# A change to a kernel

A Trainium2 kernel in Tile. Each change is traced through the code before it is run; then its result is given, and at the end why.

## The inputs

From the reference program:

~~~python
D_MODEL = 1024
BATCH = 1
SEQ = 512
DEPTH = 2
CHUNK = 64
N_META = 16
N_HEADS_A = 8
HEAD_DIM = 64
D_A = N_HEADS_A * HEAD_DIM
N_IDX_HEADS = 8
IDX_DIM = HEAD_DIM
TOPK_MAX = 256
POOL_WINDOWS = (2, 4, 8, 16)
N_POOL_GROUPS = len(POOL_WINDOWS)
D_B = D_MODEL // 2
POOL_GROUP_DIM = D_B // N_POOL_GROUPS
Q_BLOCK = 128
ROPE_THETA = 10000.0
EPS = 1e-6
NEG_INF = -1e30
IN_WIDTHS = (D_A, HEAD_DIM, HEAD_DIM, D_A, D_B, D_B, N_IDX_HEADS * IDX_DIM, IDX_DIM, N_IDX_HEADS, 2 * D_MODEL)
D_IN = sum(IN_WIDTHS)
kernel_name = 'hybrid_dsa_pool_gated_block'
_drawn_inputs = setup_inputs
def setup_inputs(seed: int = 0) -> dict:
    key = jax.random.key(seed)
    ks = jax.random.split(key, 12)
    def nrm(k, shape, scale):
        return scale * jax.random.normal(k, shape, jnp.float32)
    return {
        'x': nrm(ks[0], (BATCH, SEQ, D_MODEL), 1.0),
        'meta_tokens': nrm(ks[1], (N_META, D_MODEL), 1.0),
        'norm_gain': 1.0 + nrm(ks[2], (DEPTH, D_MODEL), 0.05),
        'w_in': nrm(ks[3], (DEPTH, D_MODEL, D_IN), D_MODEL ** -0.5),
        'q_norm_gain': 1.0 + nrm(ks[4], (DEPTH, HEAD_DIM), 0.05),
        'k_norm_gain': 1.0 + nrm(ks[5], (DEPTH, HEAD_DIM), 0.05),
        'pool_w': nrm(ks[6], (DEPTH, N_POOL_GROUPS, POOL_GROUP_DIM, POOL_GROUP_DIM), POOL_GROUP_DIM ** -0.5),
        'pool_b': nrm(ks[7], (DEPTH, D_B), 0.02),
        'pool_scale': 1.0 + nrm(ks[8], (DEPTH, D_B), 0.1),
        'w_branch_a': nrm(ks[9], (DEPTH, D_A, D_MODEL), D_A ** -0.5),
        'w_branch_b': nrm(ks[10], (DEPTH, D_B, D_MODEL), D_B ** -0.5),
        'w_out': nrm(ks[11], (DEPTH, D_MODEL, D_MODEL), D_MODEL ** -0.5),
    }
def setup_inputs(seed=0):
    import zlib
    import numpy as np
    out = dict(_drawn_inputs(seed))
    spreads = {}
    factors = {'q_norm_gain': 8.0, 'k_norm_gain': 8.0, 'pool_b': 6.016}
    for name, (base, spread) in spreads.items():
        noise = np.random.default_rng([zlib.crc32(name.encode()), seed]).standard_normal(out[name].shape)
        drawn = base * np.exp(spread * noise) if base else spread * noise
        out[name] = jnp.asarray(drawn.astype(out[name].dtype))
    for name, factor in factors.items():
        out[name] = (out[name] * factor).astype(out[name].dtype)
    return out
~~~

## The kernel

This version passes the check below. Parts that the changes do not touch are left out, as marked.

~~~python
from collections import deque
from contextlib import ExitStack
import concourse.bass as bass
import concourse.tile as tile
from concourse import mybir
from concourse._compat import with_exitstack
F32 = mybir.dt.float32
F32R = mybir.dt.float32r
# ... lines 9 to 15 stand in the diff
NM = 16
NH = 8
HD = 64
EPS = 1e-6
BIG = 1e30
TAKEN = -3e38
# ... lines 22 to 51 stand in the diff
        chunks += [[(w_rows(w_a[l], c, 512), 0)] for c in (0, 512)]
        chunks += [[(w_rows(w_out[l], c, 256), 0)] for c in (0, 256, 512, 768)]
    W = {"load": 0, "prep": 0, "use": 0}
# ... lines 55 to 69 left out
    def w_prep_enqueue():
# ... lines 71 to 79 left out
        def step(s):
            r = raws[c][s]
            a, b = s * kt // 2, (s + 1) * kt // 2
            act.copy(hi[:, a:b], r)
            dve.tensor_sub(lo[:, a:b], r, f(hi[:, a:b]))
            if s == 1:
                del raws[c]
# ... lines 87 to 95 stand in the diff
        w_prep_enqueue()
        return w
    pend = deque()
    fill = deque()
    count = [0]
    rate = [1]
    def later(fn, n=2):
        pend.append((count[0] + n, fn))
    def pump(n=1):
        for _ in range(n):
            while fill:
                try:
                    next(fill[0])
# ... lines 109 to 116 stand in the diff
        for p in due:
# ... lines 118 to 169 stand in the diff
        gk = tmp.tile([128, 64], F32, tag="gk", name="gk", bufs=1)
        gp.tensor_scalar(gk, gains[:, 1, l], -0.125, None, op0=OP.mult)
        gq = gains[:, 0, l]
        def bc(g):
            return g[:, None, :].to_broadcast([128, 5, 64])
# ... lines 175 to 186 stand in the diff
    HT = {}
    def norm_half(l, hf, rstd):
        a, n = (0, HB) if hf == 0 else (HB, T - HB)
        rb = bank("a")
        for t in ((0, 1, 2) if hf == 0 else (3, 4)):
            s, m = TOK[t]
            pe.transpose(rb[:, s - a:s - a + m], rstd[:m, t:t + 1].to_broadcast([m, 128]), ident[:m, :m])
        hi = one.tile([128, KT, n], F32R, tag=f"h{hf}hi", name=f"h{hf}hi")
        lo = one.tile([128, KT, n], F32R, tag=f"h{hf}lo", name=f"h{hf}lo")
        HT[hf] = (hi, lo)
        for k in range(KT):
            t = tmp.tile([128, HB], F32, tag="tt", name="t", bufs=6)
            dve.scalar_tensor_tensor(t[:, :n], res[:, k, a:a + n], parT[:, l * 8 + k:l * 8 + k + 1], rb[:, :n],
                                     op0=OP.mult, op1=OP.mult)
            act.copy(hi[:, k], t[:, :n])
            (gp if k % 2 else dve).tensor_sub(lo[:, k], t[:, :n], f(hi[:, k]))
    def tok_group(t, w):
        s, m = TOK[t]
        hf = 0 if t <= 2 else 1
        o = s - hf * HB
        hi, lo = HT[hf]
        ps = bank("d")
        for k in range(KT):
            for j, (h, ww) in enumerate(((hi, w[0]), (hi, w[1]), (lo, w[0]))):
                pe.matmul(ps[:m, :256], h[:, k, o:o + m], ww[:, k, :], start=k == 0 and j == 0,
                          stop=k == KT - 1 and j == 2)
        return ps
    def dense(w, mt_, hf, o, n, rhs, kt=KT):
        ps = bank("d")
        hi, lo = rhs
        wh, wl = w
        for k in range(kt):
            lh, ll = wh[:, k, mt_ * 128:(mt_ + 1) * 128], wl[:, k, mt_ * 128:(mt_ + 1) * 128]
            for j, (a, b) in enumerate(((lh, hi), (lh, lo), (ll, hi))):
                pe.matmul(ps[:, :n], a, b[:, k, o:o + n], start=k == 0 and j == 0, stop=k == kt - 1 and j == 2)
        return ps
    def swapped(ap, h):
        return ap.rearrange("p (h a d) -> p h a d", h=h, a=2)[:, :, ::-1, :]
    def kv_post(l, t, ps):
        s, m = TOK[t]
        p2 = ps[:m, :256].rearrange("p (g c) -> p g c", g=2)[:, :, 0:64]
        sq = tmp.tile([128, 64], F32, tag="tt", name="sq", bufs=6)
        ss = small(1, "ss")
        act.activation(sq[:m], ps[:m, 0:64], AF.Square, accum_out=ss[:m])
        rk = small(1, "rk")
        inv_rms(rk[:m], ss[:m], HD)
# ... lines 233 to 260 stand in the diff
        p3 = ps[:m, :256].rearrange("p (h d) -> p h d", h=4)
        t1 = tmp.tile([128, HB], F32, tag="tt", name="t1", bufs=6)
        t2 = tmp.tile([128, HB], F32, tag="tt", name="t2", bufs=6)
        v1 = t1[:m, :256].rearrange("p (h d) -> p h d", h=4)
        if normed:
            sq = tmp.tile([128, HB], F32, tag="tt", name="sq", bufs=6)
            act.activation(sq[:m, :256], ps[:m, :256], AF.Square)
            ss = small(4, "ss4")
            dve.tensor_reduce(ss[:m], sq[:m, :256].rearrange("p (h d) -> p h d", h=4), axis=AX.X, op=OP.add)
            rq = small(4, "rq")
# ... lines 271 to 277 stand in the diff
        gp.tensor_tensor(t1[:m, :256], t1[:m, :256], t2[:m, :256], op=OP.add)
        if normed:
            dve.tensor_tensor(v1, v1, rq[:m, :, None].to_broadcast([m, 4, 64]), op=OP.mult)
        qs = tmp.tile([128, 4, 128], F32R, tag="P", name="qs", bufs=3)
# ... lines 282 to 302 stand in the diff
                SC[i] = tmp.tile([128, n], F32, tag=f"sc{i}", name=f"sc{i}", bufs=1)
                dve.tensor_scalar(SC[i], r[:, :n], wsg[:, i, 0:1], 0.0, op0=OP.mult, op1=OP.add)
            else:
                dve.scalar_tensor_tensor(SC[i], r[:, :n], wsg[:, i, h:h + 1], SC[i], op0=OP.mult, op1=OP.add)
            yield
        if g == 1:
            dve.memset(SC[i][0:64, n - 64:n], -BIG)
    def topk_steps(tiles):
        for rnd in range(16):
# ... lines 312 to 321 stand in the diff
            dve.tensor_scalar(SC[i], SC[i], TAKEN, BIG, op0=OP.not_equal, op1=OP.mult)
            if i == 0:
                dve.memset(SC[0][0:64, n - 64:n], BIG)
# ... lines 325 to 416 stand in the diff
            tp = bank("d" if k % 2 else "a")
            for t in ts_:
                s, m = TOK[t]
# ... lines 420 to 454 stand in the diff
                    dst = qm[:, 4 * g:4 * g + 4, :]
                else:
# ... lines 457 to 468 stand in the diff
            for mi in range(2):
                j = 2 * c + mi
                for hf, a, n, o in halves:
                    ps = dense(w, mi, hf, o, n, HT[hf])
                    th = tmp.tile([128, HB], F32, tag="tt", name="th", bufs=6)
# ... lines 474 to 479 stand in the diff
        mlo = one.tile([128, 4, T], F32R, tag="Alo", name="mlo")
        def mix(j, u, pj, l=l, pw=pw, sb=sb, mhi=mhi, mlo=mlo, halves=halves):
            for hf, a, n, o in halves:
                ps = bank("a")
                pe.matmul(ps[:, :n], pw[:, j, :], pj[:, 16 + a:16 + a + n], start=True, stop=True)
                b = parT[:, 16 + 4 * l + j:17 + 4 * l + j]
                s = psc[:, 4 * l + j:4 * l + j + 1]
                d = sb[:, j, a:a + n]
                dve.scalar_tensor_tensor(d, ps[:, :n], b, d, op0=OP.add, op1=OP.mult)
# ... lines 489 to 499 stand in the diff
                    act.copy(u[:, 16 + a:16 + a + n], ps[:, :n])
                    group_done()
                cur, spare = u, None
# ... lines 503 to 509 stand in the diff
                wnd = float(2 << j)
# ... lines 511 to 517 stand in the diff
            for mi in range(2):
                j = j0 + mi
                if dst is None:
                    ta[j] = tmp.tile([128, T], F32, tag="B", name="ta", bufs=9)
                for hf, a, n, o in halves:
                    ps = dense(w, mi, hf, o, n, HT[hf])
# ... lines 524 to 548 stand in the diff
            w = chunk()
            for mi in range(4):
                j = 4 * c + mi
                for hf, a, n, o in halves:
                    ps = dense(w, mi, hf, a, n, (mhi, mlo), kt=4)
                    d = zb[:, j, a:a + n]
# ... lines 555 to 569 stand in the diff
            Z[hf] = (one.tile([128, KT, nn], F32R, tag=f"h{hf}hi", name=f"z{hf}hi"),
                     one.tile([128, KT, nn], F32R, tag=f"h{hf}lo", name=f"z{hf}lo"))
        for c in range(2):
            w = chunk()
            for mi in range(4):
                j = 4 * c + mi
                for hf, a, n, o in halves:
                    ps = dense(w, mi, hf, a, n, (ahi, alo), kt=4)
                    d = ta[j][:, a:a + n]
                    dve.scalar_tensor_tensor(d, d, 1.0, ps[:, :n], op0=OP.add, op1=OP.mult)
                    dve.tensor_add(d, d, zb[:, j, a:a + n])
                    act.copy(Z[hf][0][:, j, o:o + n], d)
# ... lines 582 to 608 stand in the diff
                    pe.matmul(sp[:m, t:t + 1], sq[:, s:s + m], ones, start=True, stop=True)
# ... lines 610 to 616 stand in the diff
                for t in range(1, 5):
                    s, m = TOK[t]
                    hf = 0 if t <= 2 else 1
                    o = s - hf * HB
                    tp = bank("a")
                    for b in range(2):
                        pe.transpose(tp[:, b * 128:(b + 1) * 128], res[:, 2 * c + b, s:s + 128], ident)
                    rt = tmp.tile([128, HB], F32, tag="tt", name="rt", bufs=6)
                    act.copy(rt[:, :256], tp[:, :256])
                    hi, lo = Z[hf]
                    ps = bank("d")
                    for k in range(KT):
                        for jj, (h, ww) in enumerate(((hi, w[0]), (hi, w[1]), (lo, w[0]))):
                            pe.matmul(ps[:, :256], h[:, k, o:o + m], ww[:, k, :], start=k == 0 and jj == 0,
                                      stop=k == KT - 1 and jj == 2)
                    ot = tmp.tile([128, HB], F32, tag="tt", name="ot", bufs=6)
# ... lines 633 to 640 stand in the diff
    0x3dcccccd, 0x3d99940d, 0x3d6655c2, 0x3d2cba15, 0x3d0186e3, 0x3cc2434f, 0x3c91ad39, 0x3c5a7bf2,
    0x3c23d70a, 0x3bf5b9b0, 0x3bb8449c, 0x3b8a2e77, 0x3b4f3e38, 0x3b1b690d, 0x3ae91528, 0x3aaec98e,
    0x3a83126f, 0x3a44948c, 0x3a136a16, 0x39dd1725, 0x39a5cb60, 0x3978a815, 0x393a7753, 0x390bd472]
def _tables():
    import numpy as np
    inv = np.array(_INV_FREQ, np.uint32).view(np.float32)
    ang = (np.arange(T, dtype=np.float32)[:, None] * inv[None, :]).astype(np.float64)
# ... lines 648 to 661 stand in the diff
    import concourse.bacc as bacc
# ... lines 663 to 669 stand in the diff
    args.append(nc.dram_tensor("out_0_dram", _OUT, F32, kind="ExternalOutput").ap())
    with tile.TileContext(nc) as tc:
        tile_block(tc, *args)
    r = run_bass_kernel_spmd(nc, [arrays], core_ids=[0])
    return r.results[0]["out_0_dram"]
~~~

## The check

Each version is built for the chip and then run in the instruction-level simulator with its race detector on. The run must end, and the outputs must be finite and agree with the reference within bounds. A version can fail by a data race, a semaphore race, a deadlock, NaN or inf, wrong values, a read of memory that it has not written, or a refusal by the build. The simulator fills memory that was never written with NaN and refuses most reads of bytes that still belong to an earlier tile. Tile gives a tile its slot at its first write; tiles of one tag take their slots in the order in which the code first writes them, while other ready work may be reordered; a deadlock over slots is found when the kernel is built. The race detector takes semaphore waits and drains, with what follows from them, as order. Queue order serves between TensorE's matmuls and transposes, except in the row-tile case below; on another engine it does not order a compute instruction's write after an earlier compute instruction's read, whatever the distance. It also counts as data races, when nothing orders them, two engines on one PSUM bank and 32-partition quadrant, reads included; two matmuls from different row tiles of one tiling mode into one bank and quadrant; and two Pool instructions in which different Q7 cores both read or both write the same 16 partitions, the cores being counted from each operand's start partition. A wait on an engine's compute instruction covers its earlier compute instructions. Most reads of SBUF or PSUM bytes last written under another tensor's name are refused, padding included.

## Change 1, to the kernel above

~~~diff
--- before.py
+++ after.py
@@ -9,7 +9,8 @@
 AF = mybir.ActivationFunctionType
 OP = mybir.AluOpType
 AX = mybir.AxisListType
-MANUAL = True
+def mark(label):
+    pass
 D = 1024
 KT = D // 128
 T = 528
@@ -22,30 +23,35 @@
 IDX_SCALE = (NH ** -0.5) * (HD ** -0.5)
 TOK = [(0, 16), (16, 128), (144, 128), (272, 128), (400, 128)]
 HB = 272
+NCOL = 968
+LB = 6
+LAG = 1
+R_TOPK = 1.0
+S_TOPK = 2
+R_ATT = 1.15
 NK = [144, 272, 400, 528]
 KPARTS = [[(0, 272)], [(0, 272)], [(0, 400)], [(0, 272), (272, 256)]]
 @with_exitstack
-def tile_block(ctx: ExitStack, tc: tile.TileContext, x, meta, norm_g, w_in, qn_g, kn_g, pool_w, pool_b, pool_s,
-               w_a, w_b, w_out, c_tab, out):
+def tile_block(ctx: ExitStack, tc: tile.TileContext, x, meta, w_in, pool_w, w_a, w_b, w_out, rows, hgain, c_tab, out):
     nc = tc.nc
     pe, act, dve, gp = nc.tensor, nc.scalar, nc.vector, nc.gpsimd
     one = ctx.enter_context(tc.tile_pool(name="one", bufs=1))
     wpool = ctx.enter_context(tc.tile_pool(name="wpool", bufs=2))
     tmp = ctx.enter_context(tc.tile_pool(name="tmp", bufs=2))
     psum = ctx.enter_context(tc.tile_pool(name="psum", bufs=4, space=bass.MemoryType.PSUM))
-    if MANUAL:
-        ctx.enter_context(tc.manual_schedule())
+    ctx.enter_context(tc.manual_schedule(engines={mybir.EngineType.PE}))
     def f(ap):
         return ap.bitcast(F32)
-    def bank(tag):
-        return psum.tile([128, 512], F32, tag=tag, name=tag)
+    BANKS = {"d": 3, "a": 4, "v": 1}
+    def bank(tag, dt=F32):
+        return psum.tile([128, 512], dt, tag=tag, name=tag, bufs=BANKS[tag])
     def w_rows(w, c0, cols):
         return w.rearrange("(k p) e -> p k e", p=128)[:, :, c0:c0 + cols]
     chunks = []
     for l in range(2):
         wi = w_rows(w_in[l], 0, w_in.shape[2])
         chunks.append([(wi[:, :, 512:640], 0), (wi[:, :, 2688:2816], 128)])
-        order = [2176, 2432, 0, 256, 1664, 1920, 1152, 1408, 3784, 640, 896, 4040, 4296, 4552]
+        order = [2176, 2432, 1664, 1920, 1408, 1152, 0, 640, 896, 256, 3784, 4040, 4296, 4552]
         chunks += [[(wi[:, :, c:c + 256], 0)] for c in order]
         chunks += [[(w_rows(w_b[l], c, 512), 0)] for c in (0, 512)]
         chunks += [[(wi[:, :, c:c + 256], 0)] for c in (2760, 3016, 3272, 3528)]
@@ -87,9 +93,11 @@
                 w_load()
         prep_q.append(lambda: step(0))
         prep_q.append(lambda: step(1))
-    def chunk():
+    def flush_prep():
         while prep_q:
             prep_q.popleft()()
+    def chunk():
+        flush_prep()
         c = W["use"]
         W["use"] += 1
         w = ready.pop(c)
@@ -109,8 +117,17 @@
                     break
                 except StopIteration:
                     fill.popleft()
+    credit = [0.0]
+    anchors = deque()
+    def last_dve():
+        for ins in reversed(nc.cur_bb.bb.instructions):
+            if ins.engine == mybir.EngineType.DVE:
+                return ins
     def group_done():
         count[0] += 1
+        anchors.append(last_dve())
+        if len(anchors) > LAG + 1:
+            anchors.popleft()
         if prep_q:
             prep_q.popleft()()
         due = [p for p in pend if p[0] <= count[0]]
@@ -118,52 +135,61 @@
             pend.remove(p)
         for p in due:
             p[1]()
-        pump(rate[0])
+        credit[0] += rate[0]
+        n = int(credit[0])
+        credit[0] -= n
+        pump(n)
     def flush():
         while pend:
             pend.popleft()[1]()
     def drain():
         while fill:
             pump()
-    consts = one.tile([128, 832], F32, name="consts")
+    warm = one.tile([128, 1], F32, name="warm")
+    ones = one.tile([128, 1], F32, name="ones")
+    dve.memset(ones, 1.0)
+    act.activation(warm, ones, AF.Exp)
+    consts = one.tile([128, NCOL], F32, name="consts")
     par = one.tile([32, 128], F32, name="par")
     gains = one.tile([128, 2, 2, 64], F32, name="gains")
     xt = one.tile([128, 4, D], F32, tag="C", name="xt")
     mt = one.tile([16, D], F32, tag="Alo", name="mt")
-    nc.scalar.dma_start(mt, meta)
+    dma = nc.sync.dma_start
+    dma(mt, meta)
+    dma(consts[:, :328], c_tab[:, :328])
     for t in range(2):
-        nc.scalar.dma_start(xt[:, t, :], x[0, t * 128:(t + 1) * 128, :])
-    nc.sync.dma_start(consts[:, :128], c_tab[:, :128])
+        dma(xt[:, t, :], x[0, t * 128:(t + 1) * 128, :])
+    dma(par, rows)
     w_load()
     for t in range(2, 4):
-        nc.scalar.dma_start(xt[:, t, :], x[0, t * 128:(t + 1) * 128, :])
-    gp.dma_start(par[0:16], norm_g.rearrange("l (k p) -> (l k) p", p=128))
-    gp.dma_start(par[16:24], pool_b.rearrange("l (k p) -> (l k) p", p=128))
-    gp.dma_start(par[24:32], pool_s.rearrange("l (k p) -> (l k) p", p=128))
-    gp.dma_start(consts[:, 128:], c_tab[:, 128:])
-    gp.dma_start(gains[:, 0], bass.AP(tensor=qn_g.tensor, offset=qn_g.offset, ap=[[0, 128], [64, 2], [1, 64]]))
-    gp.dma_start(gains[:, 1], bass.AP(tensor=kn_g.tensor, offset=kn_g.offset, ap=[[0, 128], [64, 2], [1, 64]]))
+        dma(xt[:, t, :], x[0, t * 128:(t + 1) * 128, :])
+    dma(consts[:, 328:], c_tab[:, 328:])
+    dma(gains, bass.AP(tensor=hgain.tensor, offset=hgain.offset, ap=[[0, 128], [128, 2], [64, 2], [1, 64]]))
     w_load()
     ident = consts[:, 0:128]
-    ctab = consts[:, 128:448].rearrange("p (t d) -> p t d", t=5)
-    stab = consts[:, 448:768].rearrange("p (t d) -> p t d", t=5)
-    rect = consts[:, 768:832].rearrange("p (g c) -> p g c", g=4)
-    ones = one.tile([128, 1], F32, name="ones")
-    dve.memset(ones, 1.0)
+    rect = consts[:, 128:192].rearrange("p (g c) -> p g c", g=4)
+    repl = consts[:16, 192:320]
+    hmask = consts[:, 320:328]
+    ctab = consts[:, 328:648].rearrange("p (t d) -> p t d", t=5)
+    stab = consts[:, 648:968].rearrange("p (t d) -> p t d", t=5)
+    identr = one.tile([128, 128], F32R, name="identr")
+    act.copy(identr, ident)
     mhalf = one.tile([128, 1], F32, name="mhalf")
     dve.memset(mhalf, -0.5)
     parT = one.tile([128, 32], F32, name="parT")
     psc = one.tile([128, 8], F32, name="psc")
     res = one.tile([128, KT, T], F32, name="res")
-    KK = one.tile([128, 4, T], F32R, name="KK")
+    KK = one.tile([128, 2, T], F32R, name="KK")
+    KI = {}
     V = one.tile([128, 4, 64], F32, name="V")
     VM = one.tile([16, 64], F32, name="VM")
     wab = one.tile([128, 4, NH], F32, name="wab")
     wsg = one.tile([128, 4, NH], F32, name="wsg")
     Cq = one.tile([128, 5, 64], F32, name="Cq")
     Sq = one.tile([128, 5, 64], F32, name="Sq")
-    CK = one.tile([128, 5, 2, 64], F32, name="CK")
-    SK = one.tile([128, 5, 2, 64], F32, name="SK")
+    Ck = one.tile([128, 5, 64], F32, name="Ck")
+    Sk = one.tile([128, 5, 64], F32, name="Sk")
+    BV = one.tile([128, 4, 2, 64], F32, name="BV")
     def small(n, name):
         return tmp.tile([128, n], F32, tag=f"sm{n}", name=name, bufs=6)
     def tables(l):
@@ -175,12 +201,9 @@
         def sw(g):
             return g.rearrange("p (a d) -> p a d", a=2)[:, None, ::-1, :].to_broadcast([128, 5, 2, 32])
         s4 = stab.rearrange("p t (a d) -> p t a d", a=2)
-        gp.tensor_tensor(CK[:, :, 0, :], ctab, bc(gk), op=OP.mult)
-        gp.tensor_tensor(SK[:, :, 0, :].rearrange("p t (a d) -> p t a d", a=2), s4, sw(gk), op=OP.mult)
-        gp.tensor_copy(CK[:, :, 1, :], ctab)
-        gp.tensor_copy(SK[:, :, 1, :], stab)
-        gp.tensor_tensor(Cq, ctab, bc(gq), op=OP.mult)
-        gp.tensor_tensor(Sq.rearrange("p t (a d) -> p t a d", a=2), s4, sw(gq), op=OP.mult)
+        for tab, g, w in ((Ck, gk, Sk), (Cq, gq, Sq)):
+            gp.tensor_tensor(tab, ctab, bc(g), op=OP.mult)
+            gp.tensor_tensor(w.rearrange("p t (a d) -> p t a d", a=2), s4, sw(g), op=OP.mult)
     def inv_rms(o, i, n):
         gp.tensor_scalar(o, i, 1.0 / n, EPS, op0=OP.mult, op1=OP.add)
         gp.tensor_tensor(o, o, mhalf[:o.shape[0], :1].to_broadcast(list(o.shape)), op=OP.pow)
@@ -233,28 +256,37 @@
         t1 = tmp.tile([128, HB], F32, tag="tt", name="t1", bufs=6)
         t2 = tmp.tile([128, HB], F32, tag="tt", name="t2", bufs=6)
         v1 = t1[:m, :128].rearrange("p (g d) -> p g d", g=2)
-        dve.tensor_tensor(v1, p2, CK[:m, t], op=OP.mult)
-        dve.tensor_tensor(t2[:m, :128].rearrange("p (g a d) -> p g a d", g=2, a=2),
-                          p2.rearrange("p g (a d) -> p g a d", a=2)[:, :, ::-1, :],
-                          SK[:m, t].rearrange("p g (a d) -> p g a d", a=2), op=OP.mult)
+        for g, (C, S) in enumerate(((Ck, Sk), (ctab, stab))):
+            dve.tensor_tensor(v1[:, g], p2[:, g], C[:m, t], op=OP.mult)
+            dve.tensor_tensor(t2[:m, 64 * g:64 * g + 64].rearrange("p (a d) -> p a d", a=2),
+                              p2[:, g].rearrange("p (a d) -> p a d", a=2)[:, ::-1, :],
+                              S[:m, t].rearrange("p (a d) -> p a d", a=2), op=OP.mult)
         if t:
-            act.copy(V[:, t - 1, :], ps[:, 64:128])
+            act.activation(V[:, t - 1, :], ps[:, 64:128], AF.Copy, scale=0.5)
             act.activation(wab[:, t - 1], ps[:, 192:200], AF.Abs, scale=IDX_SCALE)
             act.activation(wsg[:, t - 1], ps[:, 192:200], AF.Sign)
         else:
-            act.copy(VM, ps[:m, 64:128])
+            act.activation(VM, ps[:m, 64:128], AF.Copy, scale=0.5)
+            def meta_values():
+                rp = bank("a")
+                pe.matmul(rp[:, :64], repl, VM, start=True, stop=True)
+                for h in range(NH):
+                    dve.tensor_scalar(BV[:, h // 2, h % 2, :], rp[:, :64], hmask[:, h:h + 1], None, op0=OP.mult)
+            later(meta_values, 3)
         dve.tensor_add(t1[:m, :128], t1[:m, :128], t2[:m, :128])
         dve.tensor_scalar(t1[:m, :64], t1[:m, :64], rk[:m], None, op0=OP.mult)
         ks = tmp.tile([128, 4, 128], F32R, tag="P", name="ks", bufs=3)
         k4 = ks[:m].rearrange("p (g a) (b d) -> p g a b d", g=2, b=2)
         b1 = v1[:, :, None, :].to_broadcast([m, 2, 2, 64])
-        dve.tensor_copy(k4[:, :, 0], b1)
+        act.copy(k4[:, :, 0], b1)
         dve.tensor_sub(k4[:, :, 1], b1, f(k4[:, :, 0]))
         def trans():
-            tp = bank("a")
+            tp = bank("a", F32R)
             for j in range(4):
-                pe.transpose(tp[:, j * 128:j * 128 + m], f(ks[:m, j, :]), ident[:m, :m])
-            act.copy(KK[:, :, s:s + m], tp.rearrange("p (j c) -> p j c", j=4)[:, :, :m])
+                pe.transpose(tp[:, j * 128:j * 128 + m], ks[:m, j, :], identr[:m, :m])
+            t4 = f(tp).rearrange("p (g j c) -> p g j c", g=2, j=2)
+            act.copy(KK[:, :, s:s + m], t4[:, 0, :, :m])
+            act.copy(KI[0][:, :, s:s + m], t4[:, 1, :, :m])
         later(trans)
     def q_post(t, ps, normed, dst):
         s, m = TOK[t]
@@ -271,7 +303,7 @@
             inv_rms(rq[:m], ss[:m], HD)
             C, S = Cq[:m, t], Sq[:m, t]
         else:
-            C, S = CK[:m, t, 1], SK[:m, t, 1]
+            C, S = ctab[:m, t], stab[:m, t]
         dve.tensor_tensor(v1, p3, C[:, None, :].to_broadcast([m, 4, 64]), op=OP.mult)
         dve.tensor_tensor(t2[:m, :256].rearrange("p (h a d) -> p h a d", h=4, a=2), swapped(ps[:m, :256], 4),
                           S.rearrange("p (a d) -> p a d", a=2)[:, None, :, :].to_broadcast([m, 4, 2, 32]), op=OP.mult)
@@ -282,21 +314,21 @@
         act.copy(qs[:m, :, 0:64], v1)
         dve.tensor_sub(qs[:m, :, 64:128], v1, f(qs[:m, :, 0:64]))
         def trans():
-            tp = bank("a")
+            tp = bank("a", F32R)
             for h in range(4):
-                pe.transpose(tp[:, h * 128:h * 128 + m], f(qs[:m, h, :]), ident[:m, :m])
-            act.copy(dst, tp.rearrange("p (h c) -> p h c", h=4)[:, :, :m])
+                pe.transpose(tp[:, h * 128:h * 128 + m], qs[:m, h, :], identr[:m, :m])
+            act.copy(dst, f(tp).rearrange("p (h c) -> p h c", h=4)[:, :, :m])
         later(trans)
     SC = {}
     def index_steps(i, g, qS):
         n = NK[i]
         for hh in range(4):
             h = 4 * g + hh
-            r = tmp.tile([128, 544], F32, tag="L", name="r", bufs=5)
+            r = tmp.tile([128, 544], F32, tag="L", name="r", bufs=LB)
             for o, w in KPARTS[i]:
                 ps = bank("a")
-                pe.matmul(ps[:, :w], qS[:, hh, :], KK[:, 2, o:o + w], start=True, stop=False)
-                pe.matmul(ps[:, :w], qS[:, hh, :], KK[:, 3, o:o + w], start=False, stop=True)
+                pe.matmul(ps[:, :w], qS[:, hh, :], KI[0][:, 0, o:o + w], start=True, stop=False)
+                pe.matmul(ps[:, :w], qS[:, hh, :], KI[0][:, 1, o:o + w], start=False, stop=True)
                 e = min(w, n - o)
                 act.activation(r[:, o:o + e], ps[:, :e], AF.Relu, scale=wab[:, i, h:h + 1])
             if h == 0:
@@ -312,10 +344,12 @@
             m8 = {}
             for i in tiles:
                 m8[i] = small(8, "m8")
-                dve.max(m8[i], SC[i])
+                with tc.issue_after(anchors[0]):
+                    dve.max(m8[i], SC[i])
             yield
             for i in tiles:
-                dve.match_replace(SC[i], m8[i], SC[i], TAKEN)
+                with tc.issue_after(anchors[0]):
+                    dve.match_replace(SC[i], m8[i], SC[i], TAKEN)
             yield
         for i in tiles:
             n = NK[i]
@@ -325,92 +359,129 @@
         yield
     QS = {}
     SIL = {}
-    def attn_steps(i, g):
-        n = NK[i]
-        qS = QS[i, g]
-        L, mn, sm, rs = [], small(4, "mn"), small(4, "sm"), small(4, "rs")
-        for hh in range(4):
-            lt = tmp.tile([128, 544], F32, tag="L", name="lt", bufs=5)
-            L.append(lt)
-            for pi, (o, w) in enumerate(KPARTS[i]):
-                ps = bank("a")
-                pe.matmul(ps[:, :w], qS[:, hh, :], KK[:, 0, o:o + w], start=True, stop=False)
-                pe.matmul(ps[:, :w], qS[:, hh, :], KK[:, 1, o:o + w], start=False, stop=True)
-                e = min(w, n - o)
-                dve.tensor_tensor_reduce(lt[:, o:o + e], ps[:, :e], SC[i][:, o:o + e], 1.0,
-                                         3e38 if pi == 0 else mn[:, hh:hh + 1], op0=OP.add, op1=OP.min,
-                                         accum_out=mn[:, hh:hh + 1])
-            act.activation(lt[:, :n], lt[:, :n], AF.Exp, scale=-1.0, bias=mn[:, hh:hh + 1],
-                           accum_out=sm[:, hh:hh + 1])
+    split_q = []
+    def attention():
+        st, pvs, pms = {}, {}, {}
+        def logits(u):
+            i, j = divmod(u, 4)
+            n = NK[i]
+            mn, sm, rs = small(2, "mn"), small(2, "sm"), small(2, "rs")
+            if j == 0:
+                pms[i] = tmp.tile([128, NH, 16], F32, tag="pm", name="pm")
+            L = []
+            for hh in range(2):
+                h = 2 * j + hh
+                qS = QS[i, h // 4][:, h % 4, :]
+                lt = tmp.tile([128, 544], F32, tag="L", name="lt", bufs=LB)
+                L.append(lt)
+                for pi, (o, w) in enumerate(KPARTS[i]):
+                    ps = bank("a")
+                    pe.matmul(ps[:, :w], qS, KK[:, 0, o:o + w], start=True, stop=False)
+                    pe.matmul(ps[:, :w], qS, KK[:, 1, o:o + w], start=False, stop=True)
+                    e = min(w, n - o)
+                    dve.tensor_tensor_reduce(lt[:, o:o + e], ps[:, :e], SC[i][:, o:o + e], 1.0,
+                                             3e38 if pi == 0 else mn[:, hh:hh + 1], op0=OP.add, op1=OP.min,
+                                             accum_out=mn[:, hh:hh + 1])
+                act.activation(lt[:, :n], lt[:, :n], AF.Exp, scale=-1.0, bias=mn[:, hh:hh + 1],
+                               accum_out=sm[:, hh:hh + 1])
+            dve.reciprocal(rs, sm)
+            for hh in range(2):
+                act.activation(L[hh][:, 16:n], L[hh][:, 16:n], AF.Copy, scale=rs[:, hh:hh + 1])
+                dve.tensor_scalar(pms[i][:, 2 * j + hh, :], L[hh][:, 0:16], rs[:, hh:hh + 1], None, op0=OP.mult)
+            st[u] = L
+        def turn(u):
+            i = u // 4
+            L = st[u]
+            pts = []
+            for b0 in range(1, i + 2, 2):
+                bs = [b for b in (b0, b0 + 1) if b <= i + 1]
+                tp = bank("a")
+                for x_, b in enumerate(bs):
+                    for p in range(2):
+                        c = (2 * x_ + p) * 128
+                        pe.transpose(tp[:, c:c + 128], L[p][:, TOK[b][0]:TOK[b][0] + 128], ident)
+                pt = tmp.tile([128, 4, 128], F32, tag="P", name="pt", bufs=3)
+                act.copy(pt[:, :2 * len(bs)], tp[:, :256 * len(bs)].rearrange("p (a c) -> p a c", c=128))
+                pts.append((bs, pt))
+            st[u] = pts
+        def values(u):
+            i, j = divmod(u, 4)
+            if j == 0:
+                pvs[i] = bank("v")
+            for bs, pt in st.pop(u):
+                for x_, b in enumerate(bs):
+                    for p in range(2):
+                        pe.matmul(pvs[i][64 * p:64 * p + 64, j * 128:(j + 1) * 128], V[:, b - 1, :],
+                                  pt[:, 2 * x_ + p, :], start=j == 0 and b == 1, stop=False, skip_group_check=True)
+        def meta_turn(i):
+            tp = bank("a")
+            pe.transpose(tp[:, :128], pms[i].rearrange("p h c -> p (h c)"), ident)
+            pt = tmp.tile([128, 128], F32, tag="ptm", name="ptm", bufs=1)
+            act.copy(pt, tp[:, :128])
+            pms[i] = pt
+        def meta_values(i):
+            for j in range(4):
+                pe.matmul(pvs[i][:, j * 128:(j + 1) * 128], BV[:, j].rearrange("p a d -> p (a d)"), pms[i],
+                          start=False, stop=True, skip_group_check=True)
+            s = TOK[i + 1][0]
+            dst = SIL["a"][:, :, s:s + 128]
+            dve.tensor_tensor(dst, pvs[i].rearrange("p (a c) -> p a c", a=4), dst, op=OP.mult)
+            split_q.append((s, 128))
+        for u in range(-2, 17):
+            if u + 2 < 16:
+                logits(u + 2)
+            if u >= 1:
+                values(u - 1)
+                if u % 4 == 0:
+                    meta_values(u // 4 - 1)
             yield
-        dve.reciprocal(rs, sm)
-        for hh in range(4):
-            dve.tensor_scalar(L[hh][:, :n], L[hh][:, :n], rs[:, hh:hh + 1], 0.5, op0=OP.mult, op1=OP.mult)
-        yield
-        pv = bank("a")
-        prev = None
-        def pvmm(b, pt):
-            k = 16 if b == 0 else 128
-            for p in range(2):
-                pe.matmul(pv[64 * p:64 * p + 64, :256], VM if b == 0 else V[:, b - 1, :],
-                          pt[:k, p].rearrange("p a c -> p (a c)"), start=b == 0, stop=b == i + 1)
-        for b in range(i + 2):
-            s, m = TOK[b]
-            tp = bank("a")
-            for hh in range(4):
-                c = (hh % 2) * 2 + hh // 2
-                pe.transpose(tp[:m, c * 128:(c + 1) * 128], L[hh][:, s:s + m], ident)
-            pt = tmp.tile([128, 2, 2, 128], F32, tag="P", name="pt", bufs=3)
-            src = tp[:m].rearrange("p (a b c) -> p a b c", a=2, b=2)
-            if b % 2:
-                act.copy(pt[:m], src)
-            else:
-                dve.tensor_copy(pt[:m], src)
-            if prev:
-                pvmm(*prev)
-            prev = (b, pt)
+            if 0 <= u < 16:
+                turn(u)
+                if u % 4 == 3:
+                    meta_turn(u // 4)
             yield
-        pvmm(*prev)
-        s = TOK[i + 1][0]
-        dst = SIL["a"][:, 2 * g:2 * g + 2, s:s + 128]
-        dve.tensor_tensor(dst, pv[:, :256].rearrange("p (a c) -> p a c", a=2), dst, op=OP.mult)
-        yield
     def meta_attn(qm):
         ps = bank("a")
         q = qm.rearrange("p h c -> p (h c)")
         pe.matmul(ps[:, :16], q, KK[:, 0, 0:16], start=True, stop=False)
         pe.matmul(ps[:, :16], q, KK[:, 1, 0:16], start=False, stop=True)
         mn, sm = small(1, "mmn"), small(1, "msm")
-        lt = tmp.tile([128, 544], F32, tag="L", name="lt", bufs=5)
+        lt = tmp.tile([128, 544], F32, tag="L", name="lt", bufs=LB)
         dve.tensor_reduce(mn, ps[:, :16], axis=AX.X, op=OP.min)
         act.activation(lt[:, :16], ps[:, :16], AF.Exp, scale=-1.0, bias=mn, accum_out=sm)
         yield
         rs = small(1, "mrs")
         dve.reciprocal(rs, sm)
-        dve.tensor_scalar(lt[:, :16], lt[:, :16], rs, 0.5, op0=OP.mult, op1=OP.mult)
+        dve.tensor_scalar(lt[:, :16], lt[:, :16], rs, None, op0=OP.mult)
         yield
         tp = bank("a")
         pe.transpose(tp[:16, :128], lt[:, :16], ident)
         pt = tmp.tile([128, 4, 2, 16], F32, tag="P", name="pt", bufs=3)
         dve.tensor_copy(pt[:16], tp[:16, :128].rearrange("p (a b c) -> p a b c", a=4, b=2))
         yield
-        pv = bank("a")
+        pv = bank("v")
         for p in range(2):
             pe.matmul(pv[64 * p:64 * p + 64, :64], VM, pt[:16, :, p, :], start=True, stop=True)
         dst = SIL["a"][:, :, 0:16]
         dve.tensor_tensor(dst, pv[:, :64].rearrange("p (a c) -> p a c", a=4), dst, op=OP.mult)
+        split_q.append((0, 16))
         yield
     ss0 = one.tile([128, 5], F32, name="ss0")
     rstd = one.tile([128, 5], F32, name="rstd0")
     dve.memset(ss0, 1.0)
     junk = one.tile([128, D], F32, tag="Ahi", name="junk")
+    junk2 = one.tile([128, D], F32, tag="D", name="junk2")
     def x_half(hf):
         a, n = (0, HB) if hf == 0 else (HB, T - HB)
         ts_ = (0, 1, 2) if hf == 0 else (3, 4)
         for t in ts_:
             s, m = TOK[t]
             src = mt if t == 0 else xt[:, t - 1, :]
-            act.activation(junk[:m], src, AF.Square, accum_out=ss0[:m, t:t + 1])
+            if t:
+                act.activation(junk[:m], src, AF.Square, accum_out=ss0[:m, t:t + 1])
+            else:
+                dve.scalar_tensor_tensor(junk2[:m], src, 1.0, src, op0=OP.mult, op1=OP.mult,
+                                         accum_out=ss0[:m, t:t + 1])
         c = slice(0, 3) if hf == 0 else slice(3, 5)
         inv_rms(rstd[:, c], ss0[:, c], D)
         for k in range(KT):
@@ -420,35 +491,51 @@
                 src = mt if t == 0 else xt[:, t - 1, :]
                 pe.transpose(tp[:, s - a:s - a + m], src[:, k * 128:(k + 1) * 128], ident[:m, :m])
             (act.copy if k % 2 else dve.tensor_copy)(res[:, k, a:a + n], tp[:, :n])
+    mark("start")
     tp = bank("a")
     pe.transpose(tp[:, :32], par, ident[:32, :32])
     dve.tensor_copy(parT, tp[:, :32])
     dve.tensor_scalar(psc, parT[:, 24:32], 0.5, None, op0=OP.mult)
-    tables(0)
     w_prep_enqueue()
     x_half(0)
+    flush_prep()
     norm_half(0, 0, rstd)
-    x_half(1)
-    norm_half(0, 1, rstd)
+    def second_half():
+        x_half(1)
+        tables(0)
+        norm_half(0, 1, rstd)
+    hooks = {2: second_half}
     for l in range(2):
         full = [(0, 0, HB, 0), (1, HB, T - HB, 0)]
         halves = full if l == 0 else [(0, 16, HB - 16, 16), (1, HB, T - HB, 0)]
+        mark(f"{l}kv")
+        wk = chunk()
+        flush_prep()
         w = chunk()
-        rate[0] = 1
-        for t in range(5):
-            kv_post(l, t, tok_group(t, w))
+        KI[0] = one.tile([128, 2, T], F32R, tag="C", name="KI")
+        rate[0] = 3
+        def index_queries(t, g, w):
+            qi = tmp.tile([128, 4, 128], F32R, tag="B", name="qi", bufs=9)
+            q_post(t, tok_group(t, w), False, qi)
+            later(lambda: fill.append(index_steps(t - 1, g, qi)), 3)
+        for e, (what, t) in enumerate((("k", 0), ("k", 1), ("k", 2), ("q", 1), ("q", 2), ("k", 3), ("k", 4),
+                                       ("q", 3), ("q", 4))):
+            if e in hooks:
+                hooks[e]()
+            if what == "k":
+                kv_post(l, t, tok_group(t, wk))
+            else:
+                index_queries(t, 0, w)
             group_done()
-        rate[0] = 3
-        for g in range(2):
-            w = chunk()
-            for t in range(1, 5):
-                qi = tmp.tile([128, 4, 128], F32R, tag="B", name="qi", bufs=9)
-                q_post(t, tok_group(t, w), False, qi)
-                later(lambda i=t - 1, g=g, qi=qi: fill.append(index_steps(i, g, qi)), 3)
-                group_done()
+        mark(f"{l}qidx")
+        w = chunk()
+        for t in range(1, 5):
+            index_queries(t, 1, w)
+            group_done()
         if l == 0:
             qm = one.tile([128, NH, 16], F32R, name="qm")
-        for g in range(2):
+        def queries(g):
+            mark(f"{l}q")
             w = chunk()
             for t in range(0 if l == 0 else 1, 5):
                 if t == 0:
@@ -457,12 +544,7 @@
                     dst = QS[t - 1, g] = tmp.tile([128, 4, 128], F32R, tag="B", name="qq", bufs=9)
                 q_post(t, tok_group(t, w), True, dst)
                 group_done()
-        flush()
-        if l == 0:
-            tables(1)
-        drain()
-        rate[0] = 2
-        fill.append(topk_steps([0, 1, 2, 3]))
+        mark(f"{l}gate_b")
         sb = one.tile([128, 4, T], F32, tag="D", name="silb")
         for c in range(2):
             w = chunk()
@@ -474,6 +556,7 @@
                     act.activation(th[:, :n], ps[:, :n], AF.Tanh, scale=0.5)
                     dve.scalar_tensor_tensor(sb[:, j, a:a + n], th[:, :n], 1.0, ps[:, :n], op0=OP.add, op1=OP.mult)
                     group_done()
+        mark(f"{l}u_b")
         pw = one.tile([128, 4, 128], F32, tag="pw", name="pw")
         nc.sync.dma_start(pw, pool_w[l].rearrange("g c d -> c g d"))
         mhi = one.tile([128, 4, T], F32R, tag="Ahi", name="mhi")
@@ -489,11 +572,15 @@
                 act.activation(mhi[:, j, a:a + n], d, AF.Copy, scale=s)
                 dve.scalar_tensor_tensor(mlo[:, j, a:a + n], d, s, f(mhi[:, j, a:a + n]), op0=OP.mult,
                                          op1=OP.subtract)
-        for c in range(2):
+        drain()
+        rate[0] = R_TOPK
+        fill.append(topk_steps([0, 1]))
+        fill.append(topk_steps([2, 3]))
+        for c in (1, 0):
             w = chunk()
-            for mi in range(2):
+            for mi in (1, 0):
                 j = 2 * c + mi
-                u = tmp.tile([128, 544], F32, tag="L", name="u", bufs=5)
+                u = tmp.tile([128, 544], F32, tag="L", name="u", bufs=LB)
                 gp.memset(u[:, 0:16], 0.0)
                 for hf, a, n, o in full:
                     ps = dense(w, mi, hf, o, n, HT[hf])
@@ -503,7 +590,7 @@
                 for e in range(j + 1):
                     d = 1 << e
                     lo_ = 2 * d - 1
-                    nxt = spare if spare is not None else tmp.tile([128, 544], F32, tag="L", name="us", bufs=5)
+                    nxt = spare if spare is not None else tmp.tile([128, 544], F32, tag="L", name="us", bufs=LB)
                     gp.tensor_tensor(nxt[:, lo_:544], cur[:, lo_:544], cur[:, lo_ - d:544 - d], op=OP.add)
                     spare = cur if cur is not u else None
                     cur = nxt
@@ -511,7 +598,26 @@
                 gp.tensor_tensor(cur[:, 16:32], cur[:, 16:32], rect[:, j, :], op=OP.mult)
                 dve.scalar_tensor_tensor(cur[:, 16:544], cur[:, 16:544], 1.0 / wnd, u[:, 16:544], op0=OP.mult,
                                          op1=OP.subtract)
-                later(lambda j=j, u=u, cur=cur: mix(j, u, cur), 3)
+                later(lambda j=j, u=u, cur=cur: mix(j, u, cur), 4)
+        queries(0)
+        flush()
+        mark(f"{l}gate_a")
+        sa = one.tile([128, 4, T], F32, tag="D", name="sila")
+        SIL["a"] = sa
+        for c in range(2):
+            w = chunk()
+            for mi in range(2):
+                j = 2 * c + mi
+                for hf, a, n, o in halves:
+                    ps = dense(w, mi, hf, o, n, HT[hf])
+                    th = tmp.tile([128, HB], F32, tag="tt", name="th", bufs=6)
+                    act.activation(th[:, :n], ps[:, :n], AF.Tanh, scale=0.5)
+                    dve.scalar_tensor_tensor(sa[:, j, a:a + n], th[:, :n], 1.0, ps[:, :n], op0=OP.add, op1=OP.mult)
+                    group_done()
+        queries(1)
+        if l == 0:
+            tables(1)
+        mark(f"{l}mergeb")
         zb = one.tile([128, KT, T], F32, tag="C", name="zb")
         ta = {}
         def merge(w, j0, dst):
@@ -524,25 +630,27 @@
                     act.activation(ta[j][:, a:a + n] if dst is None else dst[:, j, a:a + n], ps[:, :n], AF.Tanh,
                                    scale=0.5)
                     group_done()
-        merge(chunk(), 0, zb)
+        w = chunk()
+        merge(w, 0, zb)
         flush()
-        sa = one.tile([128, 4, T], F32, tag="D", name="sila")
-        SIL["a"] = sa
-        for c in range(2):
-            w = chunk()
-            for mi in range(2):
-                j = 2 * c + mi
-                for hf, a, n, o in halves:
-                    ps = dense(w, mi, hf, o, n, HT[hf])
-                    th = tmp.tile([128, HB], F32, tag="tt", name="th", bufs=6)
-                    act.activation(th[:, :n], ps[:, :n], AF.Tanh, scale=0.5)
-                    dve.scalar_tensor_tensor(sa[:, j, a:a + n], th[:, :n], 1.0, ps[:, :n], op0=OP.add, op1=OP.mult)
-                    group_done()
-        if l == 0:
-            fill.append(meta_attn(qm))
-        for i in range(4):
-            for g in range(2):
-                fill.append(attn_steps(i, g))
+        sel = list(fill)
+        fill.clear()
+        def both():
+            att = attention()
+            if l == 0:
+                yield from meta_attn(qm)
+            todo = sel
+            for _ in att:
+                for _ in range(S_TOPK):
+                    while todo:
+                        try:
+                            next(todo[0])
+                            break
+                        except StopIteration:
+                            todo.pop(0)
+                yield
+        fill.append(both())
+        rate[0] = R_ATT
         for c in range(1, 4):
             merge(chunk(), 2 * c, zb)
         for c in range(2):
@@ -555,15 +663,20 @@
                     dve.scalar_tensor_tensor(d, d, 1.0, ps[:, :n], op0=OP.add, op1=OP.mult)
                     if hf:
                         group_done()
+        ahi = one.tile([128, 4, T], F32R, tag="Ahi", name="ahi")
+        alo = one.tile([128, 4, T], F32R, tag="Alo", name="alo")
+        def splits():
+            while split_q:
+                a, n = split_q.pop(0)
+                act.copy(ahi[:, :, a:a + n], sa[:, :, a:a + n])
+                dve.tensor_sub(alo[:, :, a:a + n], sa[:, :, a:a + n], f(ahi[:, :, a:a + n]))
+        mark(f"{l}mergea")
         for c in range(4):
             merge(chunk(), 2 * c, None)
+            splits()
         drain()
-        ahi = one.tile([128, 4, T], F32R, tag="Ahi", name="ahi")
-        alo = one.tile([128, 4, T], F32R, tag="Alo", name="alo")
-        for hf, a, n, o in halves:
-            for j in range(4):
-                act.copy(ahi[:, j, a:a + n], sa[:, j, a:a + n])
-                dve.tensor_sub(alo[:, j, a:a + n], sa[:, j, a:a + n], f(ahi[:, j, a:a + n]))
+        splits()
+        mark(f"{l}y_a")
         Z = {}
         for hf, a, n, o in halves:
             nn = HB if hf == 0 else T - HB
@@ -582,27 +695,25 @@
                     gp.tensor_sub(Z[hf][1][:, j, o:o + n], d, f(Z[hf][0][:, j, o:o + n]))
                     if hf:
                         group_done()
+        mark(f"{l}w_out")
         if l == 0:
-            sq = tmp.tile([128, 544], F32, tag="L", name="sqs", bufs=5)
+            sq = tmp.tile([128, 544], F32, tag="L", name="sqs", bufs=LB)
             rstd = one.tile([128, 5], F32, name="rstd1")
             mm = one.tile([128, 5], F32, name="msq")
             dve.memset(mm, 1.0)
-            for c in range(4):
-                w = chunk()
-                for mi in range(2):
-                    j = 2 * c + mi
-                    for hf, a, n, o in halves:
-                        ps = dense(w, mi, hf, o, n, Z[hf])
-                        d = res[:, j, a:a + n]
-                        dve.scalar_tensor_tensor(d, ps[:, :n], 0.5, d, op0=OP.mult, op1=OP.add)
-                        if j == 0:
-                            act.activation(sq[:, a:a + n], d, AF.Square)
-                        else:
-                            t = tmp.tile([128, HB], F32, tag="tt", name="tq", bufs=6)
-                            act.activation(t[:, :n], d, AF.Square)
-                            gp.tensor_tensor(sq[:, a:a + n], sq[:, a:a + n], t[:, :n], op=OP.add)
-                        group_done()
-            for hf in range(2):
+            def out_group(w, mi, j, halves):
+                for hf, a, n, o in halves:
+                    ps = dense(w, mi, hf, o, n, Z[hf])
+                    d = res[:, j, a:a + n]
+                    dve.scalar_tensor_tensor(d, ps[:, :n], 0.5, d, op0=OP.mult, op1=OP.add)
+                    if j == 0:
+                        act.activation(sq[:, a:a + n], d, AF.Square)
+                    else:
+                        t = tmp.tile([128, HB], F32, tag="tt", name="tq", bufs=6)
+                        act.activation(t[:, :n], d, AF.Square)
+                        gp.tensor_tensor(sq[:, a:a + n], sq[:, a:a + n], t[:, :n], op=OP.add)
+                    group_done()
+            def stats(hf):
                 sp = bank("a")
                 for t in ((0, 1, 2) if hf == 0 else (3, 4)):
                     s, m = TOK[t]
@@ -610,7 +721,21 @@
                     dve.tensor_copy(mm[:m, t:t + 1], sp[:m, t:t + 1])
                 c = slice(0, 3) if hf == 0 else slice(3, 5)
                 inv_rms(rstd[:, c], mm[:, c], D)
-                norm_half(1, hf, rstd)
+            for c in range(2):
+                w = chunk()
+                for mi in range(2):
+                    out_group(w, mi, 2 * c + mi, halves)
+            w2 = chunk()
+            flush_prep()
+            w3 = chunk()
+            for hs in (halves[:1], halves[1:]):
+                for c, w in ((2, w2), (3, w3)):
+                    for mi in range(2):
+                        out_group(w, mi, 2 * c + mi, hs)
+                if hs[0][0] == 0:
+                    later(lambda: stats(0), 1)
+                    later(lambda: norm_half(1, 0, rstd), 2)
+            hooks = {1: lambda: stats(1), 2: lambda: norm_half(1, 1, rstd)}
         else:
             for c in range(4):
                 w = chunk()
@@ -633,8 +758,7 @@
                     dve.scalar_tensor_tensor(ot[:, :256], ps[:, :256], 0.5, rt[:, :256], op0=OP.mult, op1=OP.add)
                     nc.sync.dma_start(out[0, s - 16:s + 112, c * 256:(c + 1) * 256], ot[:, :256])
                     group_done()
-_INS = ['x', 'meta_tokens', 'norm_gain', 'w_in', 'q_norm_gain', 'k_norm_gain', 'pool_w', 'pool_b', 'pool_scale',
-        'w_branch_a', 'w_branch_b', 'w_out']
+_INS = ['x', 'meta_tokens', 'w_in', 'pool_w', 'w_branch_a', 'w_branch_b', 'w_out']
 _OUT = (1, 512, 1024)
 _INV_FREQ = [
     0x3f800000, 0x3f3ff911, 0x3f0ff59a, 0x3ed7e89b, 0x3ea1e89b, 0x3e72d423, 0x3e361887, 0x3e088d77,
@@ -648,14 +772,16 @@
     cos, sin = np.cos(ang), np.sin(ang)
     c = np.concatenate([cos, cos], axis=1)
     s = np.concatenate([-sin, sin], axis=1)
-    tab = np.zeros((128, 832), np.float32)
+    tab = np.zeros((128, NCOL), np.float32)
     tab[:, :128] = np.eye(128)
-    for t, (a, n) in enumerate(TOK):
-        tab[:n, 128 + 64 * t:192 + 64 * t] = c[a:a + n]
-        tab[:n, 448 + 64 * t:512 + 64 * t] = s[a:a + n]
     for g in range(4):
         w = 2 << g
-        tab[:, 768 + 16 * g:784 + 16 * g] = w / np.minimum(np.arange(1, 17), w)
+        tab[:, 128 + 16 * g:144 + 16 * g] = w / np.minimum(np.arange(1, 17), w)
+    tab[:16, 192:320] = np.tile(np.eye(16), (1, 8))
+    tab[:, 320:328] = np.repeat(np.eye(8), 16, axis=0)
+    for t, (a, n) in enumerate(TOK):
+        tab[:n, 328 + 64 * t:392 + 64 * t] = c[a:a + n]
+        tab[:n, 648 + 64 * t:712 + 64 * t] = s[a:a + n]
     return tab
 def kernel(**inputs):
     import numpy as np
@@ -663,7 +789,10 @@
     from concourse.bass_utils import run_bass_kernel_spmd
     nc = bacc.Bacc("TRN2", target_bir_lowering=False, num_devices=1)
     arrays, args = {}, []
-    given = [(name, np.ascontiguousarray(inputs[name])) for name in _INS] + [("tables", _tables())]
+    given = [(name, np.ascontiguousarray(inputs[name])) for name in _INS]
+    rows = [np.asarray(inputs[n]).reshape(-1, 128) for n in ('norm_gain', 'pool_b', 'pool_scale')]
+    heads = [np.asarray(inputs[n]).reshape(-1) for n in ('q_norm_gain', 'k_norm_gain')]
+    given += [("rows", np.concatenate(rows)), ("head_gains", np.concatenate(heads)), ("tables", _tables())]
     for name, a in given:
         arrays[f"in_{name}_dram"] = a
         args.append(nc.dram_tensor(f"in_{name}_dram", a.shape, mybir.dt.from_np(a.dtype), kind="ExternalInput").ap())
~~~

### Trace

1. Diff, in order.
   - Constants: NCOL 968, LB 6 (tag "L"), R_TOPK 1.0, S_TOPK 2, R_ATT 1.15.
   - Manual order is kept only on PE. PSUM tags become d 3, a 4, v 1. The weight chunk order changes.
   - `group_done` records a DVE anchor and pumps `int(credit)` steps.
   - Constants are loaded by merged DMAs, with new slices of `consts`; `identr` is new.
   - KK is halved, KI is new (tag "C"), BV is new, and V and VM are scaled by 0.5.
   - `topk_steps` issues behind an anchor.
   - `attention()` replaces `attn_steps`, using bank "v".
   - Second-half norm moves into hooks; k and index-q groups interleave.
   - Top-k is split into two generators, `[0, 1]` and `[2, 3]`, pumped across u_b, the queries, gate_a and the first merge; the leftover goes into `both()`.
   - `ahi`/`alo` splits, w_out regrouping and host tables change.

2. PSUM space. 3 + 4 + 1 = 8 tiles of [128,512] 4-byte values, 2 KiB each, give exactly 8 banks per partition. It fits.

3. Tables. Host columns are identity 0:128, rect 128:192, repl 192:320, hmask 320:328, cos 328:648, sin 648:968. The device slices are the same numbers. `dma(consts[:, :328])` and `dma(consts[:, 328:])` write all of it. `rows` is 16 + 8 + 8 = 32 rows, matching `par`. `head_gains` holds q [2,64] then k [2,64], matching steps 128, 64, 1.

4. Weight order against uses: kv; 2176, 2432 index queries; 1664, 1920 gate_b; 1408, 1152 for `c in (1, 0)`; 0 for `queries(0)`; 640, 896 gate_a; 256 for `queries(1)`; then 3784. They agree. How many prepared chunks may be live at once (`wk` with `w`, `w2` with `w3`) rests on lines left out.

5. KI shares tag "C" with `xt`. Does its first write block the last reads of `xt`? `trans` for t=0 is due at count 2, at the end of e=1, before hook 2 runs `x_half(1)`. The copy into KI must wait for `xt`'s release, holding one "a" bank. PE then goes on to the `x_half(1)` transposes with three other "a" banks, and the Act squares and copies, being outside manual order, can run ahead of the waiting copy. No cycle follows from the printed lines.

6. Value matmuls in bank "v". For j=0, b=1, `start` is true for p=0 (partitions 0–63) and p=1 (64–127). The Trainium skill's page "PSUM — Partial Sum Buffer" says such a start clears the bits over the whole bank in the written quadrants only. Later j columns find clear bits and overwrite, and later b accumulate. So each of the four column groups starts correctly with one start per half.

7. Meta values. `rp[p] = VM[p % 16]`, masked by `p // 16 == h`, goes to BV[h//2, h%2]. `pms[i]` transposed has partitions (h, c). The product adds head 2j+p at rows 64p. Head layout agrees with `dst = SIL["a"][:, :, s:s+128]`. The 0.5 moved into V and VM, and the old 0.5 factors were dropped. Bank "v" is reused by `values(4)` at u=5, after `meta_values(0)` at u=4 and its DVE read are issued.

8. `SC` readers. `logits(u)` reads `SC[i][:, o:o + e]` as the finished mask: 0 where taken, BIG elsewhere. That form is only made by `dve.tensor_scalar(SC[i], SC[i], TAKEN, BIG, op0=OP.not_equal, op1=OP.mult)`, after 16 rounds. Are all steps emitted before `logits(0)`? In the old code the FIFO `fill` guaranteed it. In the new code `sel` is stepped beside the attention.

9. Steps in one `topk_steps`: 16 rounds with two yields is 32, and the mask is written in call 33.

10. Calls made before `both()`. `drain()` empties `fill`; index steps were all due by the end of gate_b's 8 groups. Rates before are whole numbers in layer 0, so credit is 0 and each `group_done` makes one call.
    - u_b: 4 j × 2 `full` = 8.
    - `queries(0)`: 5 in layer 0, 4 in layer 1.
    - gate_a: 2 × 2 × 2 = 8.
    - `queries(1)`: 5, or 4.
    - `merge(w, 0, zb)`: 2 × 2 = 4.

    Total 30 in layer 0 and 28 in layer 1 (a credit fraction below 1 left from 1.15 adds no call at rate 1.0). `flush()` runs only `pend`. So `sel` is `[0,1]` with 30 of 33 calls done, then `[2,3]` untouched.

11. Does `both()` catch up first? In layer 0 `yield from meta_attn(qm)` runs no `sel` step. Then `for _ in att:` calls `next(att)`, which at u=-2 runs `logits(0)` before the body reaches `next(todo[0])`. Tile orders the DVE accesses as the program writes them, so `logits(0)` reads SC[0] after 15 rounds, unmasked. Nothing closes this.

12. What is computed. SC[0] holds TAKEN = -3e38 at 120 columns and raw scores (or -BIG) elsewhere. `lt` is about -3e38 there, `mn` equals it, and `Exp` with scale -1 and bias `mn` gives exp(0) = 1 for taken columns and 0 elsewhere. `sm` is 120, so the weights are finite and uniform over the taken keys instead of softmax over logits. Rows 0–63 have only 80 visible keys, so their 120 taken columns include ones set to -BIG, which the final `memset(..., BIG)` would have excluded. With q and k gains multiplied by 8 the true softmax is sharp, so the difference is large.

13. Further trips. After the first `att` step two calls are made (31, 32), after the second the mask (33). In layer 0 heads 0–1 of tile 0 are wrong. In layer 1, 28 + 2 + 2 = 32 calls precede `logits(1)`, so heads 0–3 are wrong. For tile 2, `logits(8)` is at u=6, the 17th `next(att)`: 16 × 2 = 32 calls precede it, 62 of 66 in total in layer 0 and 60 in layer 1. SC[2] is unmasked there too.

14. Could another failure come first? The access order is tracked by Tile, so no race follows. The SC bytes were written by `index_steps` under the same tile, so the read is of initialised data. Values stay finite: -3e38 plus a logit is inside fp32 range, and the sum is at least 1. Slots of tag "B": 8 QS plus 1. `ta[1]` needs tile 0's QS free, and by mergea about 23 calls have run (12 + 8 groups × 1.15), so tiles 0 and 1 are past their logits. By the time `ta[5]` is needed about 12 more groups have run, past `logits(15)`. No cycle appears.

15. Weighing. The shortage of top-k steps is fixed by Python's order, on every schedule and in both layers, and it reaches the output through the attention branch. The KI/`xt` slot wait and the hidden weight-slot lines are only possible faults. The forecast is that the build and run should finish, with finite outputs that disagree with the reference.

Verdict before the run: it gives wrong values (chance of passing: 6 in 100).

### Result

The version read memory that it had not written, or went out of bounds.

~~~text
RuntimeError: Attempt to read data for sbuf tensor Ck_111 (id: 29) accessed memory that's uninitialized
~~~

## Trying a fix

The message says that `Ck_111` was read before anything was written there. `Ck` is written only by `tables(l)`. The change moved `tables(0)` into `second_half`, which `hooks` runs at e=2. `kv_post` for t=0 and t=1 is emitted at e=0 and e=1 and multiplies by `C[:m, t]` with C = `Ck`, so no earlier write exists to wait for. `Sk` has the same slip. The repair emits `tables(0)` before the group loop; placed after `norm_half(0, 0, rstd)`, it stays behind the first norm. The same slip stands in `both()`, as steps 10, 11 and 13 hold: `logits(0)` precedes the mask of `[0, 1]`. Finishing that generator leaves 32 calls before `logits(8)` where 33 are needed, so `S_TOPK` must rise to 3.

~~~diff
--- before.py
+++ after.py
@@ -28,5 +28,5 @@
 LAG = 1
 R_TOPK = 1.0
-S_TOPK = 2
+S_TOPK = 3
 R_ATT = 1.15
 NK = [144, 272, 400, 528]
@@ -503,6 +503,6 @@
     def second_half():
         x_half(1)
-        tables(0)
         norm_half(0, 1, rstd)
+    tables(0)
     hooks = {2: second_half}
     for l in range(2):
@@ -641,4 +641,5 @@
                 yield from meta_attn(qm)
             todo = sel
+            yield from todo.pop(0)
             for _ in att:
                 for _ in range(S_TOPK):
~~~

`Ck` and `Sk` are now written before `kv_post` reads them. The first top-k generator ends before `logits(0)`, and `logits(8)` follows 48 calls of the second, above 33. Attention starts 3 steps later in layer 0 and 5 in layer 1; tag "B" still has enough freed slots for each `ta[j]`. The remaining risk is that the new order disturbs the wait of `KI` on `xt` in tag "C" or the weight slots in left-out lines. Chance of passing: 77 in 100.

The patched version passed the check.

The run confirms that the patched version passes; it was not run on a chip. The patch cures the fault: Tile now makes the reads of `Ck` and `Sk` in `kv_post` wait for the writes that `tables(0)` emits ahead of them. It gives up issuing `tables(0)` after `x_half(1)`. No run tested the top-k edits alone. "`S_TOPK` must rise to 3" is too strong: one more call before `logits(8)` is enough. "48 calls" is room for calls; the generator yields 33 times.

## Why change 1 failed

Tile orders conflicting accesses as the code writes them: a write emitted later cannot serve an earlier read. Before the change, `tables(0)` stood ahead of `x_half(0)`, and so ahead of every `kv_post`. Layer 1 was not exposed, because `tables(1)` is issued in layer 0.

A chip would be harmed (not run): by the code, the keys of tokens 0 to 143 would be multiplied by whatever bytes lay there.

The trace in hindsight. No step visited the move of `tables(0)`. Step 1 records only the second-half norm moving into hooks, and step 5 places hook 2 after e=1 but asks only about KI and `xt`. Step 14 is false where it lets no other failure come first: for reads of unwritten data it checks only SC. Its count for `ta[5]` is also off: 10 more groups, not 12, have run by then, and in layer 0 the 34 calls made, 4 of them spent in `meta_attn`, stop just short of `logits(15)`. Step 15's forecast that the run finishes with finite outputs is false.

The top-k shortage of steps 8 to 13 recounts correctly: 30 calls in layer 0 and 28 in layer 1, against 33 needed. It was never run by itself, since the uninitialized read stopped the first run and the patched version mends both. There, `yield from todo.pop(0)` finishes the tiles 0 and 1 before `logits(0)`, and `S_TOPK = 3` finishes the tiles 2 and 3 before `logits(8)`.

To carry over. When a change moves the call that fills a table to a later place, such as a hook run at a loop index, list every reader of that table between the old place and the new one and check that a write under the same name still precedes each.
